# A change to a kernel

A Trainium2 kernel in Tile. Each change is traced through the code before it is run; then its result is given, and at the end why.

## The inputs

From the reference program:

~~~python
D_MODEL = 1024
BATCH = 1
SEQ = 2048
DEPTH = 1
CTX_LEN = 256
GRID_W = 64
MIX_W = D_MODEL
A_W = MIX_W // 2
A_GROUPS = 4
A_GROUP_DIM = A_W // A_GROUPS
A_CHUNK = 128
ROWS_PER_CHUNK = A_CHUNK // GRID_W
B_W = MIX_W - A_W
B_HEADS = 4
B_HEAD_DIM = B_W // B_HEADS
CONV_K = 3
GDN_CHUNK = 64
N_EXPERTS = 16
EC_CAPACITY = 2
EXPERT_FF = 1024
N_MOD = 6
NORM_EPS = 1e-6
COL_QKV = 3 * B_W
N_STATE_COLS = COL_QKV + 4 * B_HEADS
COL_Z_END = N_STATE_COLS + B_W
IN_COLS = COL_Z_END + 2 * A_W
kernel_name = "hybrid_gmlp_gdn_ec_dit_layer"
_drawn_inputs = setup_inputs
def setup_inputs(seed: int = 0) -> dict:
    key = jax.random.key(seed)
    ks = jax.random.split(key, 24)
    f32 = jnp.float32
    nrm = lambda k, shape, s: jax.random.normal(k, shape, f32) * s
    dt = jnp.exp(jax.random.uniform(ks[10], (DEPTH, 2, B_HEADS), f32, np.log(1e-3), np.log(1e-1)))
    return {
        "x": nrm(ks[0], (BATCH, SEQ, D_MODEL), 1.0),
        "c": nrm(ks[1], (BATCH, D_MODEL), 1.0),
        "ctx": nrm(ks[2], (BATCH, CTX_LEN, D_MODEL), 1.0),
        "c_ctx": nrm(ks[3], (D_MODEL,), 1.0),
        "w_mod": nrm(ks[4], (DEPTH, D_MODEL, N_MOD * D_MODEL), 0.5 * D_MODEL ** -0.5),
        "b_mod": nrm(ks[5], (DEPTH, N_MOD * D_MODEL), 0.02),
        "norm1_g": 1.0 + nrm(ks[6], (DEPTH, D_MODEL), 0.05),
        "norm2_g": 1.0 + nrm(ks[7], (DEPTH, D_MODEL), 0.05),
        "w_in": nrm(ks[8], (DEPTH, D_MODEL, IN_COLS), D_MODEL ** -0.5),
        "conv_w": nrm(ks[9], (DEPTH, CONV_K, COL_QKV), CONV_K ** -0.5),
        "a_log": jnp.log(jax.random.uniform(ks[11], (DEPTH, 2, B_HEADS), f32, 1.0, 16.0)),
        "dt_bias": dt + jnp.log(-jnp.expm1(-dt)),
        "gdn_norm_g": 1.0 + nrm(ks[12], (DEPTH, B_HEAD_DIM), 0.05),
        "gm_norm_g": 1.0 + nrm(ks[13], (DEPTH, A_W), 0.05),
        "gm_ws": nrm(ks[14], (DEPTH, A_GROUPS, A_CHUNK, A_CHUNK), A_CHUNK ** -0.5),
        "gm_bs": 1.0 + nrm(ks[15], (DEPTH, A_GROUPS, A_CHUNK), 0.1),
        "w_out": nrm(ks[16], (DEPTH, MIX_W, D_MODEL), MIX_W ** -0.5),
        "w_router": nrm(ks[17], (DEPTH, D_MODEL, N_EXPERTS), D_MODEL ** -0.5),
        "b_router": nrm(ks[18], (DEPTH, N_EXPERTS), 0.01),
        "w_gate": nrm(ks[19], (DEPTH, N_EXPERTS, D_MODEL, EXPERT_FF), D_MODEL ** -0.5),
        "w_up": nrm(ks[20], (DEPTH, N_EXPERTS, D_MODEL, EXPERT_FF), D_MODEL ** -0.5),
        "w_down": nrm(ks[21], (DEPTH, N_EXPERTS, EXPERT_FF, D_MODEL), EXPERT_FF ** -0.5),
        "final_norm_g": 1.0 + nrm(ks[22], (D_MODEL,), 0.05),
    }
def setup_inputs(seed=0):
    import zlib
    import numpy as np
    out = dict(_drawn_inputs(seed))
    spreads = {}
    factors = {'ctx': 8.0,
     'c_ctx': 8.0,
     'b_mod': 2.671,
     'norm1_g': 3.112,
     'norm2_g': 4.986,
     'gdn_norm_g': 7.818,
     'gm_norm_g': 6.926,
     'gm_bs': 3.569,
     'b_router': 8.0}
    for name, (base, spread) in spreads.items():
        noise = np.random.default_rng([zlib.crc32(name.encode()), seed]).standard_normal(out[name].shape)
        drawn = base * np.exp(spread * noise) if base else spread * noise
        out[name] = jnp.asarray(drawn.astype(out[name].dtype))
    for name, factor in factors.items():
        out[name] = (out[name] * factor).astype(out[name].dtype)
    return out
~~~

## The kernel

This version passes the check below. Parts that the changes do not touch are left out, as marked.

~~~python
from contextlib import ExitStack
import concourse.bass as bass
import concourse.tile as tile
from concourse import mybir
from concourse._compat import with_exitstack
F32 = mybir.dt.float32
F32R = mybir.dt.float32r
BF = mybir.dt.bfloat16
I32 = mybir.dt.int32
U16 = mybir.dt.uint16
AF = mybir.ActivationFunctionType
OP = mybir.AluOpType
AX = mybir.AxisListType
PS = bass.MemoryType.PSUM
DR = bass.MemoryType.DRAM
P = 128
D = 1024
# ... lines 18 to 21 left out
NC = 2
NT = NL + NC
NE = 16
# ... lines 25 to 29 left out
def bcast_rows(ap, n, parts=P):
    return bass.AP(tensor=ap.tensor, offset=ap.offset, ap=[[0, parts], [1, n]])
@with_exitstack
def layer_kernel(ctx, tc, x, c, cx, c_ctx, w_mod, b_mod, norm1_g, norm2_g, w_in, conv_w, a_log, dt_bias,
# ... lines 34 to 49 left out
    def etile(shape, dt, name):
        return cst2.tile(shape, dt, name=name)
    def dtile(shape, dt, name):
        return dram.tile(shape, dt, name=name)
    jp = ctile([P, P], F32, "jp")
    nc.gpsimd.iota(jp, pattern=[[1, P]], base=0, channel_multiplier=-1, allow_small_or_imprecise_dtypes=True)
    ident = ctile([P, P], F32, "ident")
    nc.vector.tensor_scalar(ident, jp, 0.0, None, op0=OP.is_equal)
    tri = etile([P, 2, P], F32, "tri")
    nc.vector.tensor_scalar(tri[:, 0, :], jp, 0.0, None, op0=OP.is_ge)
    nc.vector.tensor_scalar(tri[:, 1, :], jp, 0.0, None, op0=OP.is_le)
    negm = etile([P, 2, P], F32, "negm")
# ... lines 62 to 67 left out
    pblk_i = etile([P, 1], I32, "pblk_i")
    nc.vector.tensor_scalar(pblk_i, pid, 5, 1, op0=OP.arith_shift_right, op1=OP.bitwise_and)
    pblk = etile([P, 1], F32, "pblk")
    nc.vector.tensor_copy(pblk, pblk_i)
    cblk = etile([P, 2, 32], F32, "cblk")
    nc.gpsimd.iota(cblk, pattern=[[1, 2], [0, 32]], base=0, channel_multiplier=0,
                   allow_small_or_imprecise_dtypes=True)
    m64 = etile([P, 2, 32], F32, "m64")
    nc.vector.tensor_scalar(m64, cblk, pblk, None, op0=OP.is_equal)
    pe_i = etile([P, 1], I32, "pe_i")
    nc.vector.tensor_scalar(pe_i, pid, 3, None, op0=OP.arith_shift_right)
    pe = etile([P, 1], F32, "pe")
# ... lines 80 to 91 left out
        nc.gpsimd.tensor_scalar(cand[:, :, j], step, float(-(j + 1) if j < 3 else 0), 0.5 if j == 2 else 0.0,
                                op0=OP.mult, op1=OP.add)
    nc.gpsimd.tensor_scalar(cand[:, 0, :], cand[:, 0, :], float(HI0), None, op0=OP.add)
    nc.gpsimd.tensor_scalar(cand[:, 7, :], cand[:, 7, :], float(LO0), None, op0=OP.add)
    cK = ctile([P, 3], BF, "cK")
    nc.vector.memset(cK, 0.0)
    nc.vector.memset(cK[:, 2:3], 224.0)
    siob = ctile([P, 256], BF, "siob")
    nc.gpsimd.iota(siob, pattern=[[1, 256]], base=0, channel_multiplier=0, allow_small_or_imprecise_dtypes=True)
# ... lines 101 to 111 stand in the diff
    kv_d = [dtile([P, 4 if t >= NC else 3, 512], F32, f"kv{t}") for t in range(NT)]
    kk_d = [dtile([P, 2, 512], F32, f"kk{t}") for t in range(NT)]
    gn_d = dtile([2, NT * H, P], F32, "gn")
    rows = etile([P, P], F32, "rows")
    nc.vector.memset(rows, 0.0)
    gm_row = etile([P, 512], F32, "gm_row")
    al_row = etile([P, 8], F32, "al_row")
    dt_row = etile([P, 8], F32, "dt_row")
    br_row = etile([P, NE], F32, "br_row")
    w_rt = etile([P, KT, NE], F32, "w_rt")
    AB = etile([P, NT, 16], F32, "AB")
    cols = etile([P, P], F32, "cols")
    modc = etile([P, 48, 2], F32, "modc")
    G1 = etile([P, 2, KT], F32, "G1")
    GC = etile([P, 2, NT * H], F32, "GC")
    EGC = etile([P, 2, NT * H], F32, "EGC")
    EGK = etile([P, 2, NT * H], F32, "EGK")
    ETO = etile([P, 2, NT * H], F32, "ETO")
    NBET = etile([P, 2, NT * H], F32, "NBET")
    RQ = etile([P, NL, H], F32, "RQ")
    RQ2 = etile([P, NL, H], F32, "RQ2")
    KSS = etile([P, NT, H], F32, "KSS")
    half = ctile([P, 8], F32, "half")
    nc.vector.memset(half, 0.5)
    wsT = etile([P, 4, P], F32, "wsT")
    nhalf = ctile([P, 8], F32, "nhalf")
    nc.vector.memset(nhalf, -0.5)
    def rpow(pool, src, n, mul, add, name, np_=P, out=None):
# ... lines 140 to 144 left out
    def load_w(raw_pool, pool, src, lo_eng=None, stage=None, parts=1, cast=False):
# ... lines 146 to 149 left out
        for s in range(0, 512, 256):
# ... lines 151 to 157 left out
            for k in range(0, KT, KT // parts):
                ks = slice(k, k + KT // parts)
                if not cast:
                    nc.scalar.activation(wh[:, ks, s:s + 256], raw[:, ks], AF.Copy)
                (lo_eng or nc.vector).tensor_tensor(wl[:, ks, s:s + 256], raw[:, ks],
                                                    wh[:, ks, s:s + 256].bitcast(F32), op=OP.subtract)
# ... lines 164 to 172 left out
    with ExitStack() as pa:
        wka = pa.enter_context(tc.tile_pool(name="wka", bufs=2))
        wk = pa.enter_context(tc.tile_pool(name="wkA", bufs=2))
        ps_x = pa.enter_context(tc.tile_pool(name="psxA", bufs=2, space=PS))
        ps_p = pa.enter_context(tc.tile_pool(name="pspA", bufs=3, space=PS))
        ps_t = pa.enter_context(tc.tile_pool(name="pstA", bufs=2, space=PS))
        ps_k = pa.enter_context(tc.tile_pool(name="pskA", bufs=1, space=PS))
# ... lines 180 to 183 left out
        cps = ps_k.tile([P, 512], F32, name="kps")
        nc.tensor.transpose(cps[:, 0:16], crow, ident[0:16, 0:16])
        nc.vector.tensor_copy(cols[:, 0:16], cps[:, 0:16])
        def load_rows():
            nc.sync.dma_start(rows[16:64], b_mod.rearrange("o (k p) -> (o k) p", p=P))
            nc.sync.dma_start(rows[64:72], norm1_g.rearrange("o (k p) -> (o k) p", p=P))
            nc.sync.dma_start(rows[72:80], norm2_g.rearrange("o (k p) -> (o k) p", p=P))
            nc.sync.dma_start(rows[80:84], gm_bs.rearrange("o k p -> (o k) p"))
            nc.sync.dma_start(rows[84:120], conv_w.rearrange("o a (k p) -> (o a k) p", p=P))
            nc.sync.dma_start(rows[120:121], bcast_rows(gdn_norm_g, P, 1))
            rps = ps_k.tile([P, 512], F32, name="kps")
            nc.tensor.transpose(rps[:, :P], rows, ident)
            nc.vector.tensor_copy(cols[:, 16:P], rps[:, 16:P])
        def load_x(src, n):
            xt = wka.tile([P, D], F32, name="aF" if callable(src) else "xt", bufs=1 if callable(src) else 2)
# ... lines 199 to 202 left out
            junk = wka.tile([P, D], BF, name="junk", bufs=1)
            ssq = wk.tile([P, 1], F32, name="ssq")
            nc.scalar.activation(junk[:n], xt[:n], AF.Square, accum_out=ssq[:n])
            r = rpow(wk, ssq, 1, 1.0 / D, EPS, "rx", n)
# ... lines 207 to 209 left out
        nc.vector.tensor_copy(sc2, cols[:, 0:16].rearrange("p (w k) -> p k w", w=2))
        s4 = wk.tile([P, KT, 4], F32R, name="s4m", bufs=1)
        nc.vector.tensor_copy(s4[:, :, 0:2], sc2)
        nc.vector.tensor_tensor(s4[:, :, 2:4], sc2, s4[:, :, 0:2].bitcast(F32), op=OP.subtract)
        sel = wk.tile([4, 2], F32, name="sel", bufs=1)
        nc.vector.tensor_tensor(sel, ident[0:4, 0:2], ident[0:4, 2:4], op=OP.add)
# ... lines 216 to 221 left out
        def hsrc(xt):
            nc.vector.memset(xt[0:16], 0.0)
            nc.sync.dma_start(xt[0:7], bass.AP(tensor=x.tensor, offset=x.offset + 255 * D, ap=[[256 * D, 7], [1, D]]))
            nc.sync.dma_start(xt[7:14], bass.AP(tensor=x.tensor, offset=x.offset + 256 * D, ap=[[256 * D, 7], [1, D]]))
        hfl = wk.tile([P, KT, 14], F32, name="hf", bufs=1)
        def load_halo():
            xh = load_x(hsrc, 14)
            hps = ps_x.tile([P, KT, 14], F32, name="xps")
            for k in range(KT):
                nc.tensor.transpose(hps[:, k, :], xh[0:14, k * P:(k + 1) * P], ident[0:14, 0:14])
            nc.scalar.activation(hfl, hps, AF.Copy)
        ctx_x = None
        nsplit = 0
        for n, i in enumerate((4, 5, 6, 7, 0, 1, 2, 3)):
# ... lines 236 to 241 left out
            mcp = ps_k.tile([P, 512], F32, name="kps")
            if n in DIRECT:
                mps = ps_p.tile([P, 512], F32, name="pj")
                for k in range(KT):
                    nc.tensor.matmul(mps[0:2, 0:256], sc2[:, k, :], st[:, k, :], start=(k == 0), stop=(k == KT - 1))
                mrow = wk.tile([4, 256], F32, name="y", bufs=3)
                nc.scalar.activation(mrow[0:2], mps[0:2, 0:256], AF.Copy)
                for j in range(2):
                    nc.tensor.matmul(mcp[:, 2 * j:2 * j + 2], mrow[0:2, j * P:(j + 1) * P], ident[0:2, 0:2],
                                     start=True, stop=True)
            else:
# ... lines 253 to 256 left out
                nc.scalar.activation(mh[:, :, hf], st, AF.Copy)
                nc.vector.tensor_tensor(ml[:, :, hf], st, mh[:, :, hf].bitcast(F32), op=OP.subtract)
                mps = ps_p.tile([P, 512], F32, name="pj")
                for j, m in enumerate((mh, ml)):
                    for k in range(KT):
                        nc.tensor.matmul(mps[0:4, 0:256], s4[:, k, :], m[:, k, hf], start=(j == 0 and k == 0),
                                         stop=(j == 1 and k == KT - 1))
                mrow = wk.tile([4, 256], F32, name="y", bufs=3)
                nc.scalar.activation(mrow, mps[0:4, 0:256], AF.Copy)
                for j in range(2):
                    nc.tensor.matmul(mcp[:, 2 * j:2 * j + 2], mrow[:, j * P:(j + 1) * P], sel, start=True, stop=True)
            nc.vector.tensor_tensor(modc[:, 2 * i:2 * i + 2, :], mcp[:, 0:4].rearrange("p (j w) -> p j w", w=2),
                                    cols[:, 16 + 2 * i:18 + 2 * i][:, :, None].to_broadcast([P, 2, 2]), op=OP.add)
            if n == HL:
                load_halo()
            if n == 3:
                ctx_x = [load_x(cx[tt * P:(tt + 1) * P, :], P) for tt in range(2)]
        for w in range(2):
            nc.vector.scalar_tensor_tensor(G1[:, w, :], modc[:, 8:16, w], 1.0, cols[:, 64:72],
# ... lines 276 to 283 left out
        nc.vector.tensor_tensor(wab[:, :, 16:32], w_ab, wab[:, :, 0:16].bitcast(F32), op=OP.subtract)
        def make_halo():
            for k in range(KT):
                nc.vector.tensor_scalar(hfl[:, k, :], hfl[:, k, :], G1[:, 0, k:k + 1], modc[:, k, 0:1],
                                        op0=OP.mult, op1=OP.add)
            nc.vector.tensor_copy(halo[0], hfl)
            nc.vector.tensor_tensor(halo[1], hfl, halo[0].bitcast(F32), op=OP.subtract)
        def load_uv(i):
            c0 = NST + 512 * i
            wuv.append(load_w(raw_p, wr if i else wx, w_in[:, c0:c0 + 512], nc.gpsimd if i in UVP else None, parts=UVN[i]))
        def group(g):
            isc = g < 0
            w = 1 if isc else 0
            base = 0 if isc else g * 256
            xs = ctx_x if isc else [load_x(x[base + tt * P:base + (tt + 1) * P, :], P) for tt in range(2)]
            aF = wka.tile([P, KT, 256], F32, name="aF", bufs=1)
            aS = [wk.tile([P, KT, 258], F32R, name=f"aS{s}", bufs=2) for s in range(2)]
            for kk in range(4):
                ps = ps_x.tile([P, 2, 256], F32, name="xps")
                for k2 in range(2):
                    for tt in range(2):
                        k = 2 * kk + k2
                        nc.tensor.transpose(ps[:, k2, tt * P:(tt + 1) * P], xs[tt][:, k * P:(k + 1) * P], ident)
                for k2 in range(2):
                    k = 2 * kk + k2
                    nc.vector.tensor_scalar(aF[:, k, :], ps[:, k2, :], G1[:, w, k:k + 1], modc[:, k, w:w + 1],
                                            op0=OP.mult, op1=OP.add)
                ks = slice(2 * kk, 2 * kk + 2)
                nc.scalar.activation(aS[0][:, ks, 1:257], aF[:, ks, :], AF.Copy)
                nc.vector.tensor_tensor(aS[1][:, ks, 1:257], aF[:, ks, :], aS[0][:, ks, 1:257].bitcast(F32),
                                        op=OP.subtract)
            for s in range(2):
                for side in range(2):
                    dst = aS[s][:, :, 257 * side:257 * side + 1]
                    hi_ = (g - 1) if side == 0 else 7 + g
                    if isc or (g == 0 and side == 0) or (g == 7 and side == 1):
                        nc.vector.memset(dst.bitcast(F32), 0.0)
                        nc.vector.tensor_copy(dst, dst.bitcast(F32))
                    else:
                        nc.vector.tensor_copy(dst, halo[s][:, :, hi_:hi_ + 1].bitcast(F32))
            kl = [None, None]
            ktsl = [None, None]
            t0 = 0 if isc else NC + 2 * g
            for tt in range(2):
                if not isc:
                    for s in range(2):
                        nc.sync.dma_start(a_sp[2 * g + tt][:, s], aS[s][:, :, 1 + tt * P:1 + (tt + 1) * P].bitcast(F32))
            ab = ps_k.tile([P, 512], F32, name="kps")
            for s in range(2):
# ... lines 333 to 349 stand in the diff
                if kind < 2:
                    kts = ktsl[kind] = wk.tile([P, 2, 512], F32, name=f"kts{kind}", bufs=1)
                for c4 in range(4):
                    for fn in work.get(4 * (kind - 1 if isc else kind) + c4, ()):
                        fn()
                    if kind == 2 and not (isc and c4 % 2):
                        tt, j = divmod(c4, 2)
                        kkp = ps_k.tile([P, 512], F32, name="kps")
                        for h in range(H):
                            hs = slice(h * P, (h + 1) * P)
                            nc.tensor.matmul(kkp[:, hs], ktsl[1][:, tt, hs], ktsl[1 - j][:, tt, hs], start=True, stop=True)
                        kk = wk.tile([P, 512], F32, name="kn", bufs=3)
                        nc.scalar.activation(kk, kkp, AF.Copy)
                        nc.sync.dma_start(kk_d[t0 + tt][:, j, :], kk)
                    ct = kind * 4 + c4
                    cs = slice(c4 * P, (c4 + 1) * P)
                    pj = ps_p.tile([P, 512], F32, name="pj")
# ... lines 367 to 369 left out
                    nc.scalar.activation(y, pj[:, 1:257], AF.Copy, scale=cols[:, 96 + ct:97 + ct])
                    nc.vector.scalar_tensor_tensor(y, pj[:, 0:256], cols[:, 84 + ct:85 + ct], y,
                                                   op0=OP.mult, op1=OP.add)
                    nc.vector.scalar_tensor_tensor(y, pj[:, 2:258], cols[:, 108 + ct:109 + ct], y,
                                                   op0=OP.mult, op1=OP.add)
                    sy = (kts[:, :, cs] if kind < 2 else
                          wk.tile([P, 256], F32, name="sy", bufs=3).rearrange("p (t i) -> p t i", t=2))
                    nc.scalar.activation(sy, y.rearrange("p (t i) -> p t i", t=2), AF.Silu)
                    for tt in range(2):
                        nc.tensor.transpose(tok[tt][:, cs], sy[:, tt, :], ident)
                for tt in range(2):
                    t = t0 + tt
                    if kind == 2:
                        vt = wk.tile([P, H, P], F32, name="kn", bufs=3)
                        nc.vector.tensor_tensor(vt, tok[tt].rearrange("p (h d) -> p h d", h=H),
                                                kl[tt][:, :, None].to_broadcast([P, H, P]), op=OP.mult)
# ... lines 386 to 388 left out
                    nc.scalar.activation(sq, tok[tt], AF.Square)
                    s4 = wk.tile([P, 4], F32, name="s4")
                    nc.vector.tensor_reduce(s4, sq.rearrange("p (h d) -> p h d", h=H), axis=AX.X, op=OP.add)
                    nc.sync.dma_start(kv_d[t][:, 3 - kind, :], kts[:, tt, :])
                    if kind == 0:
# ... lines 394 to 396 left out
                    kl[tt] = wk.tile([P, H], F32, name="kl", bufs=4)
                    nc.gpsimd.tensor_tensor(kl[tt], KSS[:, t, :], half[:, 0:H], op=OP.pow)
                    kn = wk.tile([P, 512], F32, name="kn", bufs=3)
                    nc.scalar.activation(kn, tok[tt], AF.Copy)
                    nc.sync.dma_start(kv_d[t][:, 0, :], kn)
                if g == 7 and kind < 2:
                    load_uv(kind)
        bgw = {}
        def late_mod(g, at, c0):
            hl = [None, None]
            def split(i):
                j0 = 16 + 4 * g + 2 * i
                raw = raw_p.tile([P, KT, 256], F32, name="raw")
                nc.sync.dma_start(raw, w_mod[:, j0 * P:(j0 + 2) * P].rearrange("(k p) f -> p k f", p=P))
                acc = wk.tile([P, 256], F32, name="acc")
                nc.vector.tensor_scalar(acc, raw[:, 0, :], cols[:, 0:1], None, op0=OP.mult)
                for k in range(1, KT):
                    nc.vector.scalar_tensor_tensor(acc, raw[:, k, :], cols[:, k:k + 1], acc, op0=OP.mult, op1=OP.add)
                hl[i] = wk.tile([P, 512], F32R, name=("sq", "kn")[i], bufs=(1, 3)[i]).rearrange("p (n f) -> p n f", n=2)
                nc.scalar.activation(hl[i][:, 0], acc, AF.Copy)
                nc.vector.tensor_tensor(hl[i][:, 1], acc, hl[i][:, 0].bitcast(F32), op=OP.subtract)
# ... lines 418 to 440 stand in the diff
            wps = ps_k.tile([P, 512], F32, name="kps")
            for g in range(4):
                nc.tensor.transpose(wps[:, g * P:(g + 1) * P], wsn[:, g, :], ident)
            nc.scalar.activation(wsT, wps.rearrange("p (g t) -> p g t", g=4), AF.Copy)
        for m in range(8):
            late_mod(m, LMG[m // 2], LMC[m % 2])
        bgw.setdefault(MDG, {}).setdefault(2, []).append(store_mod)
        for g in range(-1, 8):
            if g == HG:
# ... lines 450 to 454 left out
    dg_d = [[dtile([96, 1024], F32, f"dg{d}_{b}") for b in range(3)] for d in range(2)]
    of_d = [dtile([P, H, 96], F32, f"of{t}") for t in range(NT)]
    ub_d = [[dtile([96, 1024], F32, f"ub{d}_{b}") for b in range(3)] for d in range(2)]
    fin_d = [[dtile([48 * 32, 64], F32, f"fin{d}_{b}") for b in range(3)] for d in range(2)]
    POS = {t: (b, i) for b, ts in enumerate(BATCH) for i, t in enumerate(ts)}
    sc_d = [dtile([P, 2, 512], F32, f"sc{t}") for t in range(NT)]
    ya_d = [dtile([P, 2, 4, P], F32, f"ya{t}") for t in range(NL)]
    zg_d = [dtile([P, 512], F32, f"zg{t}") for t in range(NL)]
    o_d = [dtile([P, 512], F32, f"o{t}") for t in range(NL)]
    def split_store(pool, ps, name, scale=1.0):
        hl = pool.tile([P, 2, 4, P], F32R, name=name)
        nc.scalar.activation(hl[:, 0], ps, AF.Copy, scale=scale)
        nc.vector.scalar_tensor_tensor(hl[:, 1], ps, scale, hl[:, 0].bitcast(F32), op0=OP.mult, op1=OP.subtract)
        return hl
    with ExitStack() as pb:
        wkb = pb.enter_context(tc.tile_pool(name="wkb", bufs=1))
        wk = pb.enter_context(tc.tile_pool(name="wkB", bufs=1))
# ... lines 472 to 477 left out
        nc.vector.tensor_scalar(cols[:, 120:121], cols[:, 120:121], 0.5, None, op0=OP.mult)
# ... lines 479 to 481 left out
        nc.sync.dma_start(br_row, bcast_rows(b_router, NE))
# ... lines 483 to 487 left out
        for d in range(2):
            nc.vector.tensor_tensor(xa[:, d], AB[:, :, 4 * d:4 * d + 4],
# ... lines 490 to 512 left out
        for d in range(2):
            nc.scalar.activation(eb[:, d], AB[:, :, 8 + 4 * d:12 + 4 * d], AF.Exp, scale=-1.0)
# ... lines 515 to 519 left out
        def gates():
# ... lines 521 to 528 left out
            nc.vector.tensor_tensor(EG2, gps[:, 2 * nh:4 * nh], GC2, op=OP.subtract)
# ... lines 530 to 533 left out
            for d in range(2):
                tp = ps_q.tile([P, 512], F32, name="kk")
                nc.tensor.transpose(tp[0:nh, 0:P], GC[:, d, :], ident)
# ... lines 537 to 540 left out
            sw = wk.tile([P, P], F32, name="sq", bufs=1).rearrange("p (e k) -> p e k", e=NE)
            nc.vector.tensor_tensor(sw, w_rt.rearrange("p k e -> p e k"), modc[:, None, 24:32, 0].to_broadcast([P, NE, KT]),
                                    op=OP.mult)
            sr = wk.tile([P, NE], F32, name="sr", bufs=1)
            nc.vector.tensor_reduce(sr, sw, axis=AX.X, op=OP.add)
            sps = ps_q.tile([P, 512], F32, name="kk")
            nc.tensor.matmul(sps[:, 0:NE], ones, sr, start=True, stop=True)
            nc.vector.tensor_tensor(br_row, sps[:, 0:NE], br_row, op=OP.add)
# ... lines 549 to 590 left out
        def mix_b(st, t):
# ... lines 592 to 595 left out
            hl = split_store(wk, pt, "yas")
            nc.sync.dma_start(ya_d[t], hl.bitcast(F32))
        def prep(t, mm):
# ... lines 599 to 625 left out
            for d in range(2):
# ... lines 627 to 629 left out
                for p in range(2):
                    rs, cs = slice(64 * p + 32 * ra, 64 * p + 32 * ra + 32), slice(64 * p + 32 * cb, 64 * p + 32 * cb + 32)
                    o0 = 64 * ra + 32 * p
# ... lines 633 to 674 left out
        def finish(s, lv, ud):
# ... lines 676 to 713 left out
            for d in range(2):
                for p in range(2):
                    r0, c0 = 64 * p + 32 * d, 64 * p + 32 * (1 - d)
                    nc.scalar.activation(UF[d][r0:r0 + 32, :, c0:c0 + 32], p2[64 * d + 32 * p:64 * d + 32 * p + 32], AF.Copy)
            yield
            p3 = lv()[:, 0:256].rearrange("p (h c) -> p h c", h=H)
            for d in range(2):
                a_ = A_[d]
                for h in range(H):
                    if d == 0:
                        nc.tensor.transpose(p3[a_, h, :], UF[d][a_, h, a_], ident[a_, a_])
                    else:
                        nc.tensor.matmul(p3[a_, h, :], UF[d][a_, h, a_], ident[a_, a_], start=True, stop=True)
            nc.scalar.activation(F, p3, AF.Copy)
# ... lines 728 to 731 left out
            nc.scalar.activation(V6, p4, AF.Copy)
# ... lines 733 to 738 left out
            for d in range(2):
                a_, b_ = A_[d], A_[1 - d]
                nc.scalar.activation(UF[d][a_, :, b_], p5[a_], AF.Copy)
            return UF
        def drive(gens):
            res = [None] * len(gens)
            live = list(enumerate(gens))
            while live:
                nxt = []
                for i, g in live:
                    try:
                        next(g)
                        nxt.append((i, g))
# ... lines 752 to 800 left out
    gt2r = late.tile([P, D], F32, name="gt2r")
    AFF = late.tile([P, 2, NE, 8], F32, name="AFF")
    with ExitStack() as pc:
        wkv = pc.enter_context(tc.tile_pool(name="wkv", bufs=1))
        wks = pc.enter_context(tc.tile_pool(name="wks", bufs=1))
        wk = pc.enter_context(tc.tile_pool(name="wkC", bufs=1))
        ow = pc.enter_context(tc.tile_pool(name="owC", bufs=1))
        ps_s = pc.enter_context(tc.tile_pool(name="pssC", bufs=3, space=PS))
        ps_m = pc.enter_context(tc.tile_pool(name="psmC", bufs=1, space=PS))
        ps_t = pc.enter_context(tc.tile_pool(name="pstC", bufs=2, space=PS))
        ps_l = pc.enter_context(tc.tile_pool(name="pslC", bufs=2, space=PS))
        S = [None, None]
        def make_rows():
            wrs = ow.tile([P, KT, 32], F32R, name="wrs", bufs=1)
            wrm = ow.tile([P, KT, NE], F32, name="wrm", bufs=1)
            nc.vector.tensor_tensor(wrm, w_rt, modc[:, 32:40, 0:1].to_broadcast([P, KT, NE]), op=OP.mult)
            nc.vector.tensor_copy(wrs[:, :, 0:NE], wrm)
# ... lines 818 to 824 stand in the diff
            for i in range(2):
                wh = wr.tile([P, KT, 512], F32R, name="wh")
                wl = wr.tile([P, KT, 512], F32R, name="wl")
                for j in range(4):
                    js = slice(j * P, (j + 1) * P)
                    cs = slice(i * 512 + j * P, i * 512 + (j + 1) * P)
                    raw = ow.tile([P, D], F32, name="ft", bufs=2).rearrange("p (k f) -> p k f", k=KT)
                    nc.sync.dma_start(raw, w_out[:, cs].rearrange("(k p) f -> p k f", p=P))
                    nc.vector.tensor_tensor(raw, raw, gt1r[:, None, cs].to_broadcast([P, KT, P]), op=OP.mult)
                    nc.scalar.activation(wh[:, :, js], raw, AF.Copy)
                    nc.vector.tensor_tensor(wl[:, :, js], raw, wh[:, :, js].bitcast(F32), op=OP.subtract)
                wo.append((wh, wl))
            return wo
        def scan(t, d, first, store, UF):
# ... lines 839 to 847 left out
            else:
# ... lines 849 to 852 left out
                for h in range(H):
                    nc.vector.scalar_tensor_tensor(vr[:, h, :], ks[:, h, :], EGC[:, d, ci + h:ci + h + 1],
                                                   vr[:, h, :], op0=OP.mult, op1=OP.subtract)
# ... lines 856 to 860 left out
            if VNE:
                for h in range(H):
                    nc.scalar.activation(vn[:, h, :], vps[:, h, :], AF.Copy, scale=NBET[:, d, ci + h:ci + h + 1])
# ... lines 864 to 877 left out
            if lat:
# ... lines 879 to 889 left out
                nc.scalar.activation(ot, av, AF.Copy)
# ... lines 891 to 897 left out
        def out_norm(t, o):
            o1 = ow.tile([P, 512], F32, name="oo", bufs=1)
            nc.sync.dma_start(o1, o_d[t])
            o = o.rearrange("p h i -> p (h i)")
            zg = ow.tile([P, 512], F32, name="zl", bufs=1)
            nc.sync.dma_start(zg, zg_d[t])
            ya = ow.tile([P, 2, 4, P], F32R, name="yal", bufs=2)
            nc.gpsimd.dma_start(ya, ya_d[t])
            xt = ow.tile([P, D], F32, name="xo", bufs=3)
# ... lines 907 to 910 left out
            s4 = ow.tile([P, 4], F32, name="s4", bufs=2)
            nc.vector.tensor_reduce(s4, sq.rearrange("p (h d) -> p h d", h=4), axis=AX.X, op=OP.add)
            nc.vector.tensor_tensor(s4, s4, RQ2[:, t, :], op=OP.mult)
            r = rpow(ow, s4, 4, 1.0 / P, EPS, "ro")
# ... lines 915 to 920 left out
            for h in range(H):
                nc.tensor.transpose(pt[:, h, :], o[:, h * P:(h + 1) * P], ident)
            yb = split_store(ow, pt, "yb", cols[:, 120:121])
# ... lines 924 to 940 left out
        def route_half(i, xt, hT, lp):
            pt = ps_t.tile([P, 4, P], F32, name="tp")
            for k in range(4):
                kk = 4 * i + k
                nc.tensor.transpose(pt[:, k, :], xt[:, kk * P:(kk + 1) * P], ident)
            ks = slice(4 * i, 4 * i + 4)
            nc.scalar.activation(hT[:, 0, ks, :], pt, AF.Copy)
            nc.vector.tensor_tensor(hT[:, 1, ks, :], pt, hT[:, 0, ks, :].bitcast(F32), op=OP.subtract)
            for j in range(2):
                for k in range(4 * i, 4 * i + 4):
# ... lines 951 to 961 stand in the diff
            nc.vector.tensor_reduce(mx[:, 0:1], lg, axis=AX.X, op=OP.max)
            nc.vector.tensor_scalar(mx[:, 0:1], mx[:, 0:1], -1.0, None, op0=OP.mult)
            nc.scalar.activation(lg, lg, AF.Exp, bias=mx[:, 0:1], accum_out=mx[:, 1:2])
            nc.vector.reciprocal(mx[:, 1:2], mx[:, 1:2])
            nc.vector.tensor_scalar(AFF[:, t % 2, :, t // 2], lg, mx[:, 1:2], None, op0=OP.mult)
        drain = [0]
        def out_proj(t, ya, yb, xt):
            ft = ow.tile([P, D], F32, name="ft", bufs=2)
            if drain[0] < 2:
# ... lines 971 to 973 left out
                ssq = ow.tile([P, 1], F32, name="ssq", bufs=2)
                nc.scalar.activation(ft, xt, AF.Square, accum_out=ssq)
                r = rpow(ow, ssq, 1, 1.0 / D, EPS, "rh")
                f_row(t, xt, r, ft, False)
                return t, xt, r
            hT = ow.tile([P, 2, KT, P], F32R, name="hT", bufs=1)
            lp = lv_c().rearrange("p (h i) -> p h i", h=4)
            ssq = ow.tile([P, 2], F32, name="ssq2", bufs=1)
            for i in range(2):
# ... lines 983 to 989 left out
                route_half(i, xt, hT, lp)
            nc.sync.dma_start(h_rows[t * P:(t + 1) * P, :], xt)
            nc.vector.tensor_tensor(ssq[:, 0:1], ssq[:, 0:1], ssq[:, 1:2], op=OP.add)
            r = rpow(ow, ssq[:, 0:1], 1, 1.0 / D, EPS, "rh")
            out_aff(t, lp, r)
            f_row(t, xt, r, ft, True)
        def out_route(t, xt, r):
            hT = ow.tile([P, 2, KT, P], F32R, name="hT", bufs=1)
            lp = lv_c().rearrange("p (h i) -> p h i", h=4) if drain[0] else ps_t.tile([P, 4, P], F32, name="tp")
            for i in range(2):
                route_half(i, xt, hT, lp)
            out_aff(t, lp, r)
# ... lines 1002 to 1018 left out
        for s in range(NT):
            late_o = s >= NC + NL // 2
            gens = [scan(t, d, s == 0, not late_o, UF[d]) for d, t in enumerate(tiles(s))]
            if 1 <= s < NT - 1:
                gens.append(finish(s + 1, lv_c, ud_c))
            res = drive(gens)
            if len(gens) > 2:
                UN = res[2]
            drain[0] = int(s == NT - 1)
            if late_o:
                for d, t in enumerate(tiles(s)):
                    pend.append((t - NC, res[d]))
# ... lines 1031 to 1037 stand in the diff
        while pend or any(f is not None for f in fly):
            drain[0] += 1
            advance(pend.pop(0) if pend else None)
    early.close()
    moe(tc, ctx, locals())
def moe(tc, ctx, env):
    nc = tc.nc
    (cst, ctile, AFF, topc, ident, ones, pid, wr, raw_p, load_w, mm3, rpow, gt2r, h_rows, f_rows, out, w_gate, w_up, w_down,
     final_norm_g) = (env[n] for n in (
         "cst", "ctile", "AFF", "topc", "ident", "ones", "pid", "wr", "raw_p", "load_w", "mm3", "rpow", "gt2r", "h_rows",
         "f_rows", "out", "w_gate", "w_up", "w_down", "final_norm_g"))
    with ExitStack() as pd:
# ... lines 1050 to 1056 left out
        ps_t = pd.enter_context(tc.tile_pool(name="pstD", bufs=2, space=PS))
        ps_c = pd.enter_context(tc.tile_pool(name="pscD", bufs=1, space=PS))
        tk = ExitStack()
        wk = tk.enter_context(tc.tile_pool(name="wkT", bufs=1))
        vp = ps_c.tile([P, 2, P], F32, name="c")
        for s in range(2):
            nc.tensor.transpose(vp[:, s, :], AFF[:, s].rearrange("p e g -> p (e g)"), ident)
# ... lines 1064 to 1068 left out
        nc.scalar.activation(V, vp.rearrange("p s n -> p (s n)"), AF.Copy)
# ... lines 1070 to 1074 left out
        for i in range(15):
# ... lines 1076 to 1100 left out
            if i == 6:
                npre = wk.tile([P, 1], F32, name="npre", bufs=1)
                nc.vector.tensor_tensor(npre, cd[:, 3:4], inc, op=OP.subtract)
# ... lines 1104 to 1112 left out
            elif i < 14:
                cd = wk.tile([P, 4], F32, name="cd", bufs=15)
                nc.vector.tensor_tensor(cd, tcd, inc.to_broadcast([P, 4]), op=OP.subtract)
# ... lines 1116 to 1142 left out
        SL = rt.tile([P, 2, NE, 8], F32, name="SL", bufs=1)
# ... lines 1144 to 1162 left out
        wk = pd.enter_context(tc.tile_pool(name="wkD", bufs=1))
# ... lines 1164 to 1207 left out
        def expert(e, st, mid=None):
# ... lines 1209 to 1211 left out
            for i in range(2):
                gw = next_w(w_gate[0, e, :, i * 512:(i + 1) * 512])
                uw = next_w(w_up[0, e, :, i * 512:(i + 1) * 512])
                for f in range(4):
# ... lines 1216 to 1224 left out
                    nc.scalar.activation(hS[0][:, ff, :], sg_, AF.Copy)
                    nc.vector.tensor_tensor(hS[1][:, ff, :], sg_, hS[0][:, ff, :].bitcast(F32), op=OP.subtract)
                if mid is not None and i == 0:
                    nx = mid()
            ye = wk.tile([P, 2, D], F32, name="ye", bufs=1)
            if e >= NE - NLAST:
                hr = wk.tile([P, 2, D], F32, name="hr", bufs=1)
                for hf in range(2):
                    off = bass.IndirectOffsetOnAxis(ap=idx[:, hf:hf + 1], axis=0)
# ... lines 1234 to 1244 left out
            if e == NE - 1:
                dws = [next_w(d) for d in dsrc]
                for hf in range(2):
                    ssq = wk.tile([P, 2], F32, name="sse", bufs=2)
                    yn = wk.tile([P, D], F32, name="ht", bufs=2)
                    for i in range(2):
# ... lines 1251 to 1253 left out
                        jk = wk.tile([P, D], BF, name="jk", bufs=1)
# ... lines 1255 to 1258 left out
                    r = rpow(wk, ssq[:, 0:1], 1, 1.0 / D, EPS, "rf")
                    nc.scalar.activation(yn[:, 0:512], yn[:, 0:512], AF.Copy, scale=r)
                    nc.vector.scalar_tensor_tensor(yn[:, 512:D], hr[:, hf, 512:D], r, fng[:, 512:D],
                                                   op0=OP.mult, op1=OP.mult)
                    nc.gpsimd.indirect_dma_start(out=out, out_offset=bass.IndirectOffsetOnAxis(ap=idx[:, hf:hf + 1], axis=0),
# ... lines 1264 to 1269 left out
            if e < NE - NLAST:
                for hf in range(2):
                    nc.gpsimd.indirect_dma_start(out=h_rows,
                                                 out_offset=bass.IndirectOffsetOnAxis(ap=idx[:, hf:hf + 1], axis=0),
                                                 in_=ye[:, hf, :], in_offset=None, compute_op=OP.add)
                return nx
            for hf in range(2):
                off = bass.IndirectOffsetOnAxis(ap=idx[:, hf:hf + 1], axis=0)
# ... lines 1278 to 1280 left out
                yn = wk.tile([P, D], F32, name="ht", bufs=2)
# ... lines 1282 to 1284 left out
        fng = wk.tile([P, D], F32, name="fng", bufs=1)
        nc.sync.dma_start(fng, bass.AP(tensor=final_norm_g.tensor, offset=final_norm_g.offset, ap=[[0, P], [1, D]]))
        def final_norm(src, dst):
            jk = wk.tile([P, D], BF, name="jk", bufs=1)
            ssq = wk.tile([P, 1], F32, name="ssq", bufs=2)
            nc.scalar.activation(jk, src, AF.Square, accum_out=ssq)
            r = rpow(wk, ssq, 1, 1.0 / D, EPS, "rf")
            nc.vector.scalar_tensor_tensor(dst, src, r, fng, op0=OP.mult, op1=OP.mult)
        def final_tile(t):
            ht = wk.tile([P, D], F32, name="ht", bufs=2)
# ... lines 1295 to 1299 left out
        with tc.issue_after(last[1].ins):
            pre.append(load_w(raw_p, wx, w_gate[0, 0, :, 512:1024], nc.gpsimd, parts=PQ, cast=C2))
        guard = tc.issue_after(last[0].ins)
        for e in range(NE):
            nx = mid = None
            if e + 1 < NE:
# ... lines 1306 to 1312 left out
            for t in FTS.get(e, ()):
# ... lines 1314 to 1322 left out
VI = 0
MIDE = range(15)
PA = 0
PB = 1.8
VNE = False
EB = 2
UVP = ()
UVN = (4, 4, 4)
MB = {mybir.EngineType.PE}
# ... lines 1332 to 1338 stand in the diff
LMC = (0, 4)
FS = (36, 43)
MA = 4
MBB = 6
DGB = 1
GLB = (2, 3, 2)
HG = 0
HL = 1
RN = 0
# ... lines 1348 to 1361 left out
TCARGS = dict(schedule_with_timeline_sim=True)
# ... lines 1363 to 1366 left out
def kernel(**inputs):
# ... lines 1368 to 1374 left out
    for name in _INS:
        a = _np.ascontiguousarray(inputs[name])
        arrays[f"in_{name}_dram"] = a
        args.append(nc.dram_tensor(f"in_{name}_dram", a.shape, _mybir.dt.from_np(a.dtype), kind="ExternalInput").ap())
    for i, (shape, dtype) in enumerate(_OUTS):
        dt = _mybir.dt.from_np(_np.dtype(dtype))
        args.append(nc.dram_tensor(f"out_{i}_dram", shape, dt, kind="ExternalOutput").ap())
# ... lines 1382 to 1386 left out
~~~

## The check

Each version is built for the chip and then run in the instruction-level simulator with its race detector on. The run must end, and the outputs must be finite and agree with the reference within bounds. A version can fail by a data race, a semaphore race, a deadlock, NaN or inf, wrong values, a read of memory that it has not written, or a refusal by the build. The simulator fills memory that was never written with NaN and refuses most reads of bytes that still belong to an earlier tile. Tile gives a tile its slot at its first write; tiles of one tag take their slots in the order in which the code first writes them, while other ready work may be reordered; a deadlock over slots is found when the kernel is built.

## Change 1, to the kernel above

~~~diff
--- before.py
+++ after.py
@@ -101,11 +101,10 @@
     topc = (blkb, belb, cand, step, cK, siob)
     sel2 = etile([32, 16], F32, "sel2")
     nc.vector.tensor_tensor(sel2, ident[0:32, 0:16], ident[0:32, 16:32], op=OP.add)
-    sel2r = etile([32, 16], F32R, "sel2r")
-    nc.vector.tensor_copy(sel2r, sel2)
     onesr = etile([P, 2], F32R, "onesr")
     nc.vector.tensor_copy(onesr, ones[:, 0:2])
-    mod_d = dtile([4, D], F32, "mod_d")
+    mod_d = dtile([8, 512], F32, "mod_d")
+    modf_d = dtile([4, D], F32, "modf_d")
     h_rows = dtile([T, D], F32, "h_rows")
     f_rows = dtile([T, D], F32, "f_rows")
     a_sp = [dtile([P, 2, KT, P], F32, f"a_sp{t}") for t in range(NL)]
@@ -333,17 +332,13 @@
                 for k in range(KT):
                     nc.tensor.matmul(ab[0:32, 0:256], wab[:, k, :], aS[s][:, k, 1:257],
                                      start=(s == 0 and k == 0), stop=(s == 1 and k == KT - 1))
-            abs_ = wk.tile([32, 512], F32R, name="kn", bufs=3).rearrange("p (n f) -> p n f", n=2)
-            nc.scalar.activation(abs_[:, 0], ab[0:32, 0:256], AF.Copy)
-            nc.vector.tensor_tensor(abs_[:, 1], ab[0:32, 0:256], abs_[:, 0].bitcast(F32), op=OP.subtract)
-            def ab_sel():
-                for tt in range(2):
-                    for j in range(2):
-                        nc.tensor.matmul(ab[:, 256 + 16 * tt:272 + 16 * tt], abs_[:, j, tt * P:(tt + 1) * P], sel2r,
-                                         start=(j == 0), stop=(j == 1))
-                nc.vector.tensor_copy(AB[:, t0:t0 + 2, :], ab[:, 256:288].rearrange("p (t e) -> p t e", t=2))
-            work = dict(bgw.get(g, {}))
-            work.setdefault(ABC, []).append(ab_sel)
+            abs_ = wk.tile([32, 256], F32, name="abs_", bufs=1)
+            nc.scalar.activation(abs_, ab[0:32, 0:256], AF.Copy)
+            for tt in range(2):
+                nc.tensor.matmul(ab[:, 256 + 16 * tt:272 + 16 * tt], abs_[:, tt * P:(tt + 1) * P], sel2,
+                                 start=True, stop=True)
+            nc.vector.tensor_copy(AB[:, t0:t0 + 2, :], ab[:, 256:288].rearrange("p (t e) -> p t e", t=2))
+            work = bgw.get(g, {})
             for kind in range(1 if isc else 0, 3):
                 wh, wl = wq[kind]
                 tok = [ps_t.tile([P, 512], F32, name="tok") for tt in range(2)]
@@ -418,23 +413,27 @@
             def fin():
                 mcp = ps_k.tile([P, 512], F32, name="kps")
                 for i in range(2):
-                    for j in range(2):
-                        o0 = 4 * i + 2 * j
-                        for n in range(2):
-                            nc.tensor.matmul(mcp[:, o0:o0 + 2], hl[i][:, n, j * P:(j + 1) * P], onesr,
-                                             start=(n == 0), stop=(n == 1))
-                j0 = 16 + 4 * g
-                nc.vector.tensor_tensor(modc[:, j0:j0 + 4, 0], mcp[:, 0:8:2], cols[:, 16 + j0:20 + j0], op=OP.add)
+                    for n in range(2):
+                        nc.tensor.matmul(mcp[0:2, i * 256:(i + 1) * 256], onesr, hl[i][:, n], start=(n == 0), stop=(n == 1))
+                mr = wk.tile([P, 512], F32, name="kn", bufs=3)
+                nc.scalar.activation(mr[0:1], mcp[0:1], AF.Copy)
+                nc.sync.dma_start(mod_d[g:g + 1], mr[0:1])
             for c, fn in ((c0, lambda: split(0)), (c0 + LMS, lambda: split(1)), (c0 + LMF, fin)):
                 bgw.setdefault(at, {}).setdefault(c, []).append(fn)
         def store_mod():
+            mt = wk.tile([P, 256], F32, name="y", bufs=3)[:, 0:P]
+            nc.sync.dma_start(mt[32:64], mod_d.rearrange("m (k p) -> (m k) p", p=P))
+            nc.vector.tensor_tensor(mt[32:64], mt[32:64], rows[32:64], op=OP.add)
+            mps = ps_k.tile([P, 512], F32, name="kps")
+            nc.tensor.transpose(mps[:, 0:32], mt[32:64], ident[32:64, 32:64])
+            nc.scalar.activation(modc[:, 16:48, 0], mps[:, 0:32], AF.Copy)
             nc.vector.scalar_tensor_tensor(modc[:, 32:40, 0], modc[:, 32:40, 0], 1.0, cols[:, 72:80],
                                            op0=OP.add, op1=OP.mult)
             mps = ps_k.tile([P, 512], F32, name="kps")
             nc.tensor.transpose(mps[0:32, 0:P], modc[:, 16:48, 0], ident)
             mr = wk.tile([32, 256], F32, name="y", bufs=3)[:, 0:P]
             nc.scalar.activation(mr, mps[0:32, 0:P], AF.Copy)
-            nc.sync.dma_start(mod_d.rearrange("m (k p) -> (m k) p", p=P), mr)
+            nc.sync.dma_start(modf_d.rearrange("m (k p) -> (m k) p", p=P), mr)
         def make_ws():
             wsn = wk.tile([P, 4, P], F32, name="kn", bufs=3)
             nc.sync.dma_start(wsn, gm_ws[0].rearrange("g t s -> t g s"))
@@ -818,7 +817,7 @@
             nc.vector.tensor_tensor(wrs[:, :, NE:32], wrm, wrs[:, :, 0:NE].bitcast(F32), op=OP.subtract)
             gt1r = ow.tile([P, D], F32, name="xo", bufs=3)
             for i, dst in enumerate((gt1r, bcr[:, 1], bcr[:, 0], gt2r)):
-                nc.sync.dma_start(dst, bass.AP(tensor=mod_d.tensor, offset=mod_d.offset + i * D, ap=[[0, P], [1, D]]))
+                nc.sync.dma_start(dst, bass.AP(tensor=modf_d.tensor, offset=modf_d.offset + i * D, ap=[[0, P], [1, D]]))
             return wrs, gt1r
         def load_wo(gt1r):
             wo = []
@@ -951,11 +950,9 @@
                     nc.tensor.matmul(lp[0:32, 0, :], wrs[:, k, :], hT[:, j, k, :], start=(j == 0 and k == 0),
                                      stop=(j == 1 and k == KT - 1))
         def out_aff(t, lp, r):
-            lt = ow.tile([32, 2, P], F32R, name="lt", bufs=1)
-            nc.scalar.activation(lt[:, 0], lp[0:32, 0, :], AF.Copy)
-            nc.vector.tensor_tensor(lt[:, 1], lp[0:32, 0, :], lt[:, 0].bitcast(F32), op=OP.subtract)
-            for j in range(2):
-                nc.tensor.matmul(lp[:, 1, 0:NE], lt[:, j], sel2r, start=(j == 0), stop=(j == 1))
+            lt = ow.tile([32, P], F32, name="lt", bufs=1)
+            nc.scalar.activation(lt, lp[0:32, 0, :], AF.Copy)
+            nc.tensor.matmul(lp[:, 1, 0:NE], lt, sel2, start=True, stop=True)
             lg = ow.tile([P, NE], F32, name="lg", bufs=2)
             nc.vector.scalar_tensor_tensor(lg, lp[:, 1, 0:NE], r, br_row, op0=OP.mult, op1=OP.add)
             mx = ow.tile([P, 2], F32, name="mxe", bufs=2)
@@ -1031,7 +1028,7 @@
                     if len(pend) > LAG:
                         advance(pend.pop(0))
             UF = UN
-            if s == 2:
+            if s == MRS:
                 bcr = ow.tile([P, 2, D], F32, name="bcr", bufs=1)
                 wrs, gt1r = make_rows()
                 wo = load_wo(gt1r)
@@ -1332,7 +1329,7 @@
 PACE = True
 GS = (6, 7, 10)
 MDG = 6
-ABC = 1
+MRS = 2
 LMS = 1
 LMF = 3
 LMG = (1, 2, 3, 4)
~~~

### Trace

1. Hunks in order.
 - Constants: `sel2r` goes; `mod_d` becomes `[8, 512]`; `modf_d` `[4, D]` is new in DRAM.
 - `group`: `abs_` moves from tag `kn` (F32R, hi/lo) to its own tag `abs_`, F32 `[32, 256]`, bufs=1. The select matmuls run at once against `sel2`, and `work` is the dict from `bgw` itself.
 - `fin`: the matmul operands swap; the row goes to a `kn` tile and then to `mod_d[g:g+1]`.
 - `store_mod`: reads `mod_d` back, adds `rows[32:64]`, transposes into `modc[:, 16:48, 0]`, and stores the result to `modf_d`.
 - `make_rows`: reads `modf_d`.
 - `out_aff`: `lt` becomes F32 `[32, P]` with a single matmul.
 - `s == MRS` with `MRS = 2`; `ABC` goes.

2. Does removing `sel2r` leave a use behind? Its printed users were `ab_sel` and `out_aff`, and both now name `sel2`. `ABC` was read only in `work.setdefault(ABC, ...)`, also removed. Left-out lines cannot be checked. `sel2` is still written by `nc.vector.tensor_tensor(sel2, ident[0:32, 0:16], ident[0:32, 16:32], op=OP.add)`.

3. The `ab` tile. The group `ab[0:32, 0:256]` ends at s=1, k=7. ACT copies it into `abs_`, all 32 x 256. For tt=0 the stationary is `abs_[:, 0:128]` (32 partitions, 128 columns) and the moving operand is `sel2` `[32, 16]`, so the output is `[128, 16]` at columns 256..271. tt=1 fills 272..287. Both operands are plain F32. `start=True` clears the bank's bits, as the Trainium skill's PSUM page states, but not its data, and nothing accumulates afterwards. The copy reads 256..287, exactly the columns written.
 - Could K=128 writes and K=32 writes meet in one bank? The select matmul needs `abs_`, which ACT writes only after the accumulation has completed. A real dependency separates them.

4. Does sum precision change? The old path split `ab` into F32R hi and lo and added both. The new path feeds F32 data with 0/1 weights in an F32 matmul. The value is the same: column e plus column 16+e.

5. Is `work = bgw.get(g, {})` a hazard? It is only read, through `work.get(...)`; the old `setdefault` that needed the copy is gone. For g=-1 or g=0 an empty dict serves.

6. `fin`. `onesr` is `[P, 2]` F32R and `hl[i][:, n]` is `[P, 256]` F32R, giving output `[2, 256]`. i=0 writes columns 0..255, with n=0 starting and n=1 adding lo. At i=1 the start clears bits for the same bank and quadrant, but group i=0 has already stopped, so its sums remain. Row 0 columns 0..511 are all written before `mcp[0:1]` is read. Every row equals the sum over partitions, which is the dot product with `cols[:, k]` already folded into `acc`.
 - Layout: i covers chunks 16+4g+2i and the next one, so `mod_d[g]` holds chunks 16+4g..19+4g. With g=0 that is 16..19; g=3 is 28..31; g=7 is 44..47. The `g` here is the parameter of `late_mod`, called with m in 0..7.

7. Can the extra `kn` tile block the tag? Splits sit at c0 and c0+1 and `fin` at c0+3, with c0 in (0, 4): indices 0, 1, 3 or 4, 5, 7. `hl[1]` takes a `kn` slot at 1 or 5, and `mr` takes one at 3 or 7. The printed `kn` uses fall after the c4 loop of kind 1, or within and after kind 2, thus outside both windows. So `hl[1]` and `mr` hold two of three slots. The third belongs to an earlier tile whose last reader is a DMA or a copy that depends on neither. `mr` needs `mcp`, which needs `hl[0]` (`sq`, taken at index 0 or 4) and `hl[1]`, both written earlier. There is no cycle. Moving `abs_` out of `kn` removes one holder.

8. `ps_k` has a single slot. `ab` is now finished before any `work` function runs; `mcp` is released by the ACT copy. In `store_mod` the first `mps` is read into `modc`, and the second `mps` is a transpose of `modc` that comes after it. The chain runs one way.

9. `store_mod` read-back. It sits in `bgw[6][2]`; late mods run at g 1..4, two m values each, so all eight rows of `mod_d` are issued before the read. All issue on sync, but issue order alone proves nothing. The DRAM tile's write/read overlap gives the completion wait, since `mod_d` is a pool tile and every access goes through it.
 - Shapes: `"m (k p) -> (m k) p"` with m=8, k=4 gives 32 rows of 128, row r = chunk 16+r. The destination `mt[32:64]` is 32 x 128.
 - Bias: `rows[16:64]` holds `b_mod` chunks 0..47, so row 32+r is chunk 16+r. This matches. Printed lines write `rows` only in the memset and `load_rows`.
 - Both SBUF inputs and the output of the add start at partition 32, the same quadrant, so the VectorE hang rule over mismatched quadrants does not apply.

10. The transpose of `mt[32:64]` with `ident[32:64, 32:64]`: both operands start at partition 32, the identity block is a true 32 x 32 identity, and the output `[128, 32]` starts at partition 0. Could its row tile at 32 overlap another TensorE write in that bank? The previous `kps` tile was released by its reader, and the next transpose waits for ACT and then for VectorE's `modc[:, 32:40, 0]` update. Both sides are ordered by completion. Only partitions 32..63 of `mt` are read, and those were written.

11. `modc` availability. The values for chunks 16..47 now appear only at g=6 instead of after each `fin`. The printed readers, `modc[:, None, 24:32, 0]` in `gates` and `modc[:, 32:40, 0:1]` in `make_rows`, come in later phases. The +1 and `cols[:, 72:80]` scaling follows the ACT write once.

12. Tag `y`, bufs=3: `mt` ends at the transpose and `mr` at the store. A body `y` written before them ends with its SiLU, and nothing feeds back.

13. `make_rows` reads `modf_d + i * D`. `modf_d` `[4, D]` is filled as 32 rows of 128, chunks 16..47, hence rows gt1, shift, scale, gt2 as before. `mod_d` in its new shape has no other printed reader.

14. `out_aff`: `lt` `[32, 128]` is fully written, and the matmul with `sel2` gives `[128, 16]` in `lp[:, 1, 0:NE]`. The bank is shared with `lp[0:32, 0, :]`, but `lt` already depends on ACT having finished that read.

15. Space: `abs_` adds 1 KiB in phase A; `sel2r` and half of `lt` are given back. The totals cannot be formed from the printed lines.

16. Weighing: no fault was found in operand rules, ordering, layout or tags. The riskiest new access is the `mod_d` read into `mt[32:64]`; it is closed by the `mod_d` tile dependency and by `bgw.setdefault(MDG, {}).setdefault(2, []).append(store_mod)` with MDG=6, after LMG's last value of 4. What remains is the 1 KiB of SBUF and hidden uses of removed names. The forecast is that the version passes.

Verdict before the run: it passes the check (chance of passing: 90 in 100).

### Result

The version passed the check.

## Why change 1 passed

A near version read memory that it had not written, or went out of bounds:

~~~text
RuntimeError: Attempt to read data for sbuf tensor modc_195 (id: 34) accessed memory that's uninitialized
~~~

From that version to this one:

~~~diff
--- before.py
+++ after.py
@@ -339,4 +339,5 @@
                                  start=True, stop=True)
             nc.vector.tensor_copy(AB[:, t0:t0 + 2, :], ab[:, 256:288].rearrange("p (t e) -> p t e", t=2))
+            work = bgw.get(g, {})
             for kind in range(1 if isc else 0, 3):
                 wh, wl = wq[kind]
@@ -345,4 +346,6 @@
                     kts = ktsl[kind] = wk.tile([P, 2, 512], F32, name=f"kts{kind}", bufs=1)
                 for c4 in range(4):
+                    for fn in work.get(4 * (kind - 1 if isc else kind) + c4, ()):
+                        fn()
                     if kind == 2 and not (isc and c4 % 2):
                         tt, j = divmod(c4, 2)
~~~

The easiest place to break is the path that fills `modc[:, 16:48, 0]`. The printed mod loop writes only chunks 0 to 15: `i` runs 0 to 7 with two chunks each. Chunks 16 to 47 come only from callbacks stored in `bgw`: `split`, `fin` and `store_mod`.

Two places keep this right: `work = bgw.get(g, {})`, and in the c4 loop `for fn in work.get(4 * (kind - 1 if isc else kind) + c4, ()):` with `fn()`. The late mods run at g = 1 to 4, two per group, and fill eight rows of `mod_d`. At g = 6 `store_mod` reads them back and writes 32 columns of `modc`.

The near version lacks both the dictionary lookup and the calls, so no callback runs. Its message says that `modc_195` was read uninitialized. It does not name the reader; a likely one is `modc[:, None, 24:32, 0]` in `gates` or `modc[:, 32:40, 0:1]` in `make_rows`. The rule that decides is the check's own: a version can fail by a read of memory that it has not written, and the near version did.

The new read-back also holds. Rows 32 to 63 of `rows` carry bias chunks 16 to 47, `mt[32:64]` matches them, and the `mod_d` pool tile ties the load to the eight stores.

On a chip. No chip run of this version is shown, and a pass in the simulator leaves that open.

The trace in hindsight. The forecast was right. Steps 5, 9 and 11 decide it: the callbacks are read through `work.get(...)`, all eight rows precede g = 6, and the readers of chunks 16 to 47 come later. The recount agrees: splits at 0 and 1 or 4 and 5, `fin` at 3 or 7, 1 KiB for `abs_`. Step 5's "For g=-1 or g=0 an empty dict serves" rests on a guess, since left-out lines may register other callbacks there. Step 7 places the printed `kn` uses outside both windows but passes over `wsn` in `make_ws`, which takes a `kn` slot at a point whose call is not printed; only the successful build settles that case. Steps 2 and 15 rest partly on left-out lines; the pass settles hidden uses of the removed names and the space. Steps 5 and 9 never stated that `modc` chunks 16 to 47 have no writer other than these callbacks; the near run bears this out for the columns that its reader touched.

To carry over. When an edit rewrites how deferred callbacks are looked up, check that the lookup and the call loop both remain, and list which columns have those callbacks as their only writer before the first read.
